# A change to a kernel

A Trainium2 kernel in Tile. Each change is traced through the code before it is run; then its result is given, and at the end why.

## The inputs

From the reference program:

~~~python
D_MODEL = 1024
BATCH = 1
SEQ = 2048
DEPTH = 1
D_MIX = D_MODEL
DN_WIDTH = D_MIX // 2
DN_HEAD_K = 128
DN_HEAD_V = 128
DN_HEADS = DN_WIDTH // DN_HEAD_V
CONV_WIDTH = 4
CHUNK = 64
DF_WIDTH = D_MIX - DN_WIDTH
DF_HEAD_QK = 64
DF_HEAD_V = 2 * DF_HEAD_QK
DF_HEADS = DF_WIDTH // DF_HEAD_V
Q_BLOCK = 128
EPS = 1e-6
DN_QK = DN_HEADS * DN_HEAD_K
DN_V = DN_HEADS * DN_HEAD_V
DF_QK = DF_HEADS * 2 * DF_HEAD_QK
DF_V = DF_HEADS * DF_HEAD_V
COL_SIZES = (DN_QK, DN_QK, DN_V, DN_V, DN_HEADS, DN_HEADS, DF_QK, DF_QK, DF_V, DF_V)
IN_COLS = sum(COL_SIZES)
COL_OFFSETS = tuple(int(o) for o in np.cumsum(COL_SIZES)[:-1])
kernel_name = "hybrid_gdn_diffattn_parallel_heads"
_drawn_inputs = setup_inputs
def setup_inputs(seed: int = 0) -> dict:
    key = jax.random.key(seed)
    ks = jax.random.split(key, 16)
    f32 = jnp.float32
    x = jax.random.normal(ks[0], (BATCH, SEQ, D_MODEL), f32)
    norm_gain = 1.0 + 0.05 * jax.random.normal(ks[1], (DEPTH, D_MODEL), f32)
    w_in = jax.random.normal(ks[2], (DEPTH, D_MODEL, IN_COLS), f32) * D_MODEL ** -0.5
    conv_w = jax.random.normal(ks[3], (DEPTH, CONV_WIDTH, DN_QK * 2 + DN_V), f32) * CONV_WIDTH ** -0.5
    a_log = jnp.log(jax.random.uniform(ks[4], (DEPTH, DN_HEADS), f32, 1.0, 16.0))
    dt = jnp.exp(jax.random.uniform(ks[5], (DEPTH, DN_HEADS), f32,
                                    math.log(1e-3), math.log(1e-1)))
    dt_bias = dt + jnp.log(-jnp.expm1(-dt))
    dn_out_gain = 1.0 + 0.05 * jax.random.normal(ks[6], (DEPTH, DN_HEAD_V), f32)
    q_gain = 1.0 + 0.05 * jax.random.normal(ks[7], (DEPTH, DF_HEAD_QK), f32)
    k_gain = 1.0 + 0.05 * jax.random.normal(ks[8], (DEPTH, DF_HEAD_QK), f32)
    lambda_q1 = 0.1 * jax.random.normal(ks[9], (DEPTH, DF_HEAD_QK), f32)
    lambda_k1 = 0.1 * jax.random.normal(ks[10], (DEPTH, DF_HEAD_QK), f32)
    lambda_q2 = 0.1 * jax.random.normal(ks[11], (DEPTH, DF_HEAD_QK), f32)
    lambda_k2 = 0.1 * jax.random.normal(ks[12], (DEPTH, DF_HEAD_QK), f32)
    df_out_gain = 1.0 + 0.05 * jax.random.normal(ks[13], (DEPTH, DF_HEAD_V), f32)
    w_out = jax.random.normal(ks[14], (DEPTH, D_MIX, D_MODEL), f32) * D_MIX ** -0.5
    return {"x": x, "norm_gain": norm_gain, "w_in": w_in, "conv_w": conv_w,
            "a_log": a_log, "dt_bias": dt_bias, "dn_out_gain": dn_out_gain,
            "q_gain": q_gain, "k_gain": k_gain, "lambda_q1": lambda_q1,
            "lambda_k1": lambda_k1, "lambda_q2": lambda_q2, "lambda_k2": lambda_k2,
            "df_out_gain": df_out_gain, "w_out": w_out}
def setup_inputs(seed=0):
    import zlib
    import numpy as np
    out = dict(_drawn_inputs(seed))
    spreads = {}
    factors = {'dn_out_gain': 2.958,
     'q_gain': 3.467,
     'k_gain': 3.811,
     'lambda_q1': 27.087,
     'lambda_k1': 40.67,
     'lambda_k2': 27.496,
     'df_out_gain': 3.69,
     'lambda_q2': 8.0}
    for name, (base, spread) in spreads.items():
        noise = np.random.default_rng([zlib.crc32(name.encode()), seed]).standard_normal(out[name].shape)
        drawn = base * np.exp(spread * noise) if base else spread * noise
        out[name] = __import__('jax').numpy.asarray(drawn.astype(out[name].dtype))
    for name, factor in factors.items():
        out[name] = (out[name] * factor).astype(out[name].dtype)
    return out
~~~

## The kernel

This version passes the check below. Parts that the changes do not touch are left out, as marked.

~~~python
from contextlib import ExitStack
import numpy as np
import concourse.bass as bass
import concourse.tile as tile
from concourse import mybir
from concourse.masks import make_identity
from concourse._compat import with_exitstack
F32 = mybir.dt.float32
F32R = mybir.dt.float32r
AF = mybir.ActivationFunctionType
ALU = mybir.AluOpType
AX = mybir.AxisListType
P = 128
T = 2048
D = 1024
KT = D // P
H = 4
HALF = 1024
G = 512
NCH = 4
EPS = 1e-6
LAMBDA_INIT = 0.8 - 0.6
NEG = -(2.0**100)
DOWN = 2.0**-11
C_DQ, C_DK, C_DV, C_DZ = 0, 512, 1024, 1536
C_BA = 2048
C_FQ, C_FK, C_FV, C_FZ = 2056, 2568, 3080, 3592
LD = 3
WB = 4
ORDER = ((0, 0, 1, 1), (0, 0, 1, 1))
RATE = 5.25
RATE_T = 5.25
RATE_D = 5.25
SLACK = 4
LOWER = [(h, g) for h in (0, 1, 2, 3) for g in (0, 1, 2, 3)]
LASTG = (4, 5, 6, 7)
UPPER = [(h, g) for h in (2, 3, 1) for g in (4, 5, 6, 7)] + [(0, g) for g in LASTG]
SEQ = LOWER + UPPER
HEADS = [h for h in range(4) if h != SEQ[-1][0]] + [SEQ[-1][0]]
MXB = 1
AHEAD = 3
GA = 1
QSB = 3
BESIDE = 4
ZBESIDE = 4
QKB = 5
RATE_A = 1.0
RATE_B = 1.0
RATE_C = 5.0
KB = (2, 2)
LAGX = 5
SPB = 3
WTP = 2
EP = "ep"
EPB = 1
OTB = 1
LEADS = (0.0, 0.0, 0.0)
WOR = 2
EXB = 14
WTB = 4
LEVELS = [1, 2, 4, 8, 16, 32, 64]
def level_masks():
    s = np.arange(P)[:, None]
    c = np.arange(P)[None, :]
    m = [((s // (2 * b) == c // (2 * b)) & (s // b % 2 == 0) & (c // b % 2 == 1)) for b in LEVELS]
    return np.ascontiguousarray(np.stack(m, 1).astype(np.float32))
def f(ap):
    return ap.bitcast(F32)
@with_exitstack
def hybrid_kernel(
    ctx: ExitStack,
    tc: tile.TileContext,
    x: bass.AP,
    norm_gain: bass.AP,
    w_in: bass.AP,
    conv_w: bass.AP,
    a_log: bass.AP,
    dt_bias: bass.AP,
    dn_out_gain: bass.AP,
    q_gain: bass.AP,
    k_gain: bass.AP,
# ... lines 82 to 89 left out
):
    nc = tc.nc
    V, A, PL, SY = nc.vector, nc.scalar, nc.gpsimd, nc.sync
    last = [None]
    class Recorder:
        def matmul(self, *a, **k):
            last[0] = nc.tensor.matmul(*a, **k)
        def transpose(self, *a, **k):
            last[0] = nc.tensor.transpose(*a, **k)
    PE = Recorder()
    def mingle(a, b, rate, slack=0, drain=True):
        credit = 0.0
        steps = [None] * (slack + 1)
        done = object()
        while a or (b and drain):
            last[0] = None
            r = next(a, done) if a else "wait"
            if last[0]:
                steps = steps[1:] + last
            step = steps[0]
            credit = rate[0] if r else credit + rate[0]
            q = None
            while b and (credit > 0 or not a) and not q:
                with tc.issue_after(step.ins) if step else ExitStack():
                    q = next(b, done)
                credit -= 1.0
            assert not (r == "wait" and q == "wait"), "stuck"
            a = None if r is done else a
            b = None if q is done else b
# ... lines 119 to 123 left out
    const = ctx.enter_context(tc.tile_pool(name="const", bufs=1))
    dram = ctx.enter_context(tc.tile_pool(name="dram", bufs=1, space=bass.MemoryType.DRAM))
    p1 = ExitStack()
    pg = ExitStack()
    PSUM = bass.MemoryType.PSUM
    psf = p1.enter_context(tc.tile_pool(name="psf", bufs=1, space=PSUM))
    def qt_(name):
        return psf.tile([P, NCH, P], F32, tag="qt", name=name, bufs=1)
    def pj(name):
        return psf.tile([P, G], F32, tag="pj", name=name, bufs=2)
    def bc(ap, shape):
        return ap.broadcast_to(shape)
    kst_d = [dram.tile([2, P, T], F32, name=f"kst_d{h}") for h in range(H)]
    qst_d = [dram.tile([2, P, T], F32, name=f"qst_d{h}") for h in range(H)]
    v_d = [dram.tile([T, 2 * P], F32, name=f"v_d{h}") for h in range(2)]
    z_d = [dram.tile([P, T], F32, name=f"z_d{h}") for h in range(H)]
    mx_d = [[dram.tile([2, 8, P, G], F32, name=f"mx_d{g}")] for g in range(T // G)]
    zdn_d = [dram.tile([P, T], F32, name=f"zdn_d{h}") for h in range(H)]
    part_d = [dram.tile([P, D], F32, name=f"part_d{i}") for i in range(T // P)]
    gc_d = [dram.tile([H, 8, P], F32, name=f"gc_d{i}") for i in range(2)]
    xp = p1.enter_context(tc.tile_pool(name="xp", bufs=1))
    wp = p1.enter_context(tc.tile_pool(name="wp", bufs=2))
    fp = p1.enter_context(tc.tile_pool(name="fp", bufs=1))
    gp = pg.enter_context(tc.tile_pool(name="gp", bufs=1, side="right"))
    psg = pg.enter_context(tc.tile_pool(name="psg", bufs=1, space=PSUM, side="right"))
    mhalf = const.tile([P, 16], F32, name="mhalf")
    V.memset(mhalf, -0.5)
    xts = {}
    evacuated = [None]
    normed = [None]
    ngt = fp.tile([8, P], F32, tag="cy", name="ngt", bufs=2)
    def load_x(g):
        parts = []
        for jp in range(2):
            ssx = xp.tile([P, 2, 2], F32, tag="ssx", name="ssx", bufs=2)
            xt = []
            for j in range(2):
                t0 = (4 * g + 2 * jp + j) * P
                name = f"xt{g}_{2 * jp + j}"
                if g == 1:
                    tag = ("l_qTe", "l_AT", "l_kd", "l_Ub")[2 * jp + j]
                    ts = [gp.tile([P, D // 2], F32, tag=tag, name=f"{name}{i}", bufs=3) for i in range(2)]
                elif g == 0 and jp == 0:
                    ts = [gp.tile([P, D // 2], F32, tag=f"u{j}_{i}", name=f"{name}{i}") for i in "bc"]
                elif jp == 0:
                    ts = [wp.tile([P, 4 * 264], F32, tag="ld", name=name, bufs=LD)[:, :D]]
                else:
                    ts = [gp.tile([P, D], F32, tag="kq", name=name, bufs=2)]
                w = D // len(ts)
                for i, t in enumerate(ts):
                    SY.dma_start(out=t, in_=xd[t0 : t0 + P, i * w : (i + 1) * w])
                    if t0 == 0 and i == 0:
                        SY.dma_start(out=ngt, in_=norm_gain[0].rearrange("(a b) -> a b", b=P))
                    sq = fp.tile([P, w], F32, tag="hl", name="xsq", bufs=2)
                    A.activation(sq, t, AF.Square, accum_out=ssx[:, j, i : i + 1])
                if len(ts) == 2:
                    V.tensor_tensor(ssx[:, j, 0:1], ssx[:, j, 0:1], ssx[:, j, 1:2], op=ALU.add)
                xt.append(ts)
            r = xp.tile([P, 2], F32, tag="rx", name="rx", bufs=2)
            for js in (slice(0, 1), slice(1, 2)) if g == 0 else (slice(0, 2),):
                V.tensor_scalar(r[:, js], ssx[:, js, 0], 1.0 / D, EPS, op0=ALU.mult, op1=ALU.add)
                normed[0] = PL.tensor_tensor(r[:, js], r[:, js], mhalf[:, js], op=ALU.pow)
                for j in range(js.start, js.stop):
                    for t in xt[j]:
                        V.tensor_scalar(t, t, r[:, j : j + 1], None, op0=ALU.mult)
            parts.append(xt)
        xts[g] = parts
    load_x(0)
    ident = const.tile([P, P], F32, name="ident")
    make_identity(nc, ident)
    identr = const.tile([P, P], F32R, name="identr")
    V.tensor_copy(identr, ident)
    ones = const.tile([P, P], F32, name="ones")
    V.memset(ones, 1.0)
    utri = const.tile([P, P], F32, name="utri")
    PL.affine_select(utri, ones, pattern=[[1, P]], compare_op=ALU.is_ge, fill=0.0, base=0, channel_multiplier=-1)
    lmask = const.tile([P, 7, P], F32, name="lmask")
    ab = const.tile([P, 2, H], F32, name="ab")
    nea = const.tile([P, H], F32, name="nea")
    dtb = ab[:, 1, :]
    lv = const.tile([P, 1], F32, name="lv")
    ngp = qt_("ngp")
    PE.transpose(ngp[:, 0, 0:8], ngt, ident[0:8, 0:8])
    ngain = const.tile([P, 8], F32, name="ngain")
    V.tensor_copy(ngain, ngp[:, 0, 0:8])
    cc = const.tile([P, 60], F32, name="cc")
    convc = cc[:, 8:56].rearrange("p (j a) -> p j a", a=12)
    kg = cc[:, 57:58]
    qg = const.tile([P, 1], F32, name="qg")
    dng = const.tile([P, 1], F32, name="dng")
    dfg = const.tile([P, 1], F32, name="dfg")
    carry = const.tile([P, 12, 3], F32, name="carry")
    V.memset(carry, 0.0)
    def tmp(i, n):
        return gp.tile([P, NCH, P], F32, tag=f"u{i}_a", name=f"tmp{i}").rearrange("p a b -> p (a b)")[:, :n]
    def late_constants():
        crow = tmp(0, P)[0:60]
        V.memset(crow[0:8], 0.0)
        SY.dma_start(out=crow[8:56], in_=conv_w[0].rearrange("j (a b) -> (j a) b", b=P))
        for i in range(2):
            SY.dma_start(out=crow[56:57, 64 * i : 64 * i + 64], in_=q_gain)
            SY.dma_start(out=crow[57:58, 64 * i : 64 * i + 64], in_=k_gain)
        SY.dma_start(out=crow[58:59], in_=dn_out_gain)
        SY.dma_start(out=crow[59:60], in_=df_out_gain)
        ccp = qt_("ccp")
        PE.transpose(ccp[:, 0, 0:60], crow, ident[0:60, 0:60])
        V.tensor_copy(cc, ccp[:, 0, 0:60])
        V.tensor_scalar(qg, cc[:, 56:57], 0.125, None, op0=ALU.mult)
        V.tensor_scalar(dng, cc[:, 58:59], 0.5, None, op0=ALU.mult)
        V.tensor_scalar(dfg, cc[:, 59:60], 0.5 * (1.0 - LAMBDA_INIT) / DOWN * 2.0**9, None, op0=ALU.mult)
        PL.dma_start(out=ab[:, 0, :], in_=a_log[0].partition_broadcast(P))
        PL.dma_start(out=ab[:, 1, :], in_=dt_bias[0].partition_broadcast(P))
        lams = tmp(1, 512)
        lamt = lams[:, 0:256].rearrange("p (a b) -> p a b", b=64)
        for i, a in enumerate((lambda_q1, lambda_k1, lambda_q2, lambda_k2)):
            PL.dma_start(out=lamt[:, i, :], in_=a[0].partition_broadcast(P))
        PL.dma_start(out=lmask, in_=masks)
        lamp = lams[:, 256:384].rearrange("p (a b) -> p a b", b=64)
        V.tensor_tensor(lamp, lamt[:, 0::2, :], lamt[:, 1::2, :], op=ALU.mult)
        V.tensor_reduce(lams[:, 384:386], lamp, axis=AX.X, op=ALU.add)
        lame = lams[:, 386:388]
        A.activation(lame, lams[:, 384:386], AF.Exp)
        V.scalar_tensor_tensor(lv, lame[:, 1:2], -LAMBDA_INIT, lame[:, 0:1], op0=ALU.add, op1=ALU.subtract)
        A.activation(nea, ab[:, 0, :], AF.Exp)
        V.tensor_scalar(nea, nea, -1.0, None, op0=ALU.mult)
    def ua(gg, name, dt=F32):
        return psg.tile([P, NCH, P], dt, tag=f"ua{gg}", name=name, bufs=1)
    xhl = {}
    def prologue(g):
        xh = xp.tile([P, KT, G], F32R, tag="xh", name=f"xh{g}", bufs=2)
        xl = xp.tile([P, KT, G], F32R, tag="xl", name=f"xl{g}", bufs=2)
        for jp, xt in enumerate(xts.pop(g)):
            cs = slice(2 * jp * P, 2 * (jp + 1) * P)
            for k2 in range(KT // 2):
                if g == 1 or (g == 0 and k2 > 1):
                    tp = ua(k2 % 2, "xtp") if (k2 + jp) % 2 else psg.tile([P, NCH, P], F32, tag="op", name="xtp", bufs=2)
# ... lines 260 to 263 left out
                for kk in range(2):
                    k = 2 * k2 + kk
                    for j in range(2):
                        n = KT // len(xt[j])
                        PE.transpose(tp[:, 2 * kk + j, :], xt[j][k // n][:, k % n * P : (k % n + 1) * P], ident)
                for kk in range(2):
                    k = 2 * k2 + kk
                    tpf = tp[:, 2 * kk : 2 * kk + 2, :].rearrange("p a b -> p (a b)")
                    evacuated[0] = A.activation(xh[:, k, cs], tpf, AF.Copy, scale=ngain[:, k : k + 1])
                    V.scalar_tensor_tensor(xl[:, k, cs], tpf, ngain[:, k : k + 1], f(xh[:, k, cs]), op0=ALU.mult, op1=ALU.subtract)
                yield
        xhl[g] = (xh, xl)
    def load_w(segs, name):
        n = sum(c for _, c in segs)
        w = []
        for kh in range(2):
            raw = wp.tile([P, 4 * 264], F32, tag="ld", name=f"wr_{name}", bufs=LD).rearrange("p (k c) -> p k c", k=4)
            o = 0
            for c0, c in segs:
                SY.dma_start(out=raw[:, :, o : o + c], in_=wd[:, 4 * kh : 4 * kh + 4, c0 : c0 + c])
                o += c
            for k2 in range(2):
                hi = wp.tile([P, 2, 264], F32R, tag="whi", name=f"wh_{name}", bufs=WB)
                lo = wp.tile([P, 2, 264], F32R, tag="wlo", name=f"wl_{name}", bufs=WB)
                rw = raw[:, 2 * k2 : 2 * k2 + 2, :n]
                A.copy(hi[:, :, :n], rw)
                PL.tensor_tensor(lo[:, :, :n], rw, f(hi[:, :, :n]), op=ALU.subtract)
                w.append((hi, lo))
        return w
    def proj_ct(w, c0, g):
# ... lines 294 to 325 left out
    def token_scalars(hf, ba):
        S3 = [P, H, 8]
        def t(name):
            return gp.tile(S3, F32, tag=f"ts_{name}", name=f"ts_{name}{hf}", bufs=2 if name in ("beta", "edk") else 1)
        beta = t("beta")
        A.activation(beta, ba[:, 0:4, :], AF.Tanh, scale=0.5)
        V.tensor_scalar(beta, beta, 0.5, 0.5, op0=ALU.mult, op1=ALU.add)
        y = t("y")
        V.tensor_tensor(y, ba[:, 4:8, :], bc(dtb.unsqueeze(2), S3), op=ALU.add)
# ... lines 335 to 338 left out
        V.tensor_scalar(s, e, 2.0, None, op0=ALU.add)
        V.reciprocal(s, s)
        V.tensor_tensor(s, s, e, op=ALU.mult)
        s2 = t("s2")
        V.tensor_tensor(s2, s, s, op=ALU.mult)
# ... lines 344 to 348 left out
        V.tensor_tensor(pl, pl, s, op=ALU.mult)
        V.scalar_tensor_tensor(y, y, 0.0, pl, op0=ALU.max, op1=ALU.add)
        V.tensor_tensor(y, y, bc(nea.unsqueeze(2), S3), op=ALU.mult)
# ... lines 352 to 355 left out
        gcl = gp.tile([P, 2, H, 8], F32, tag="ts_gcl", name=f"ts_gcl{hf}", bufs=2)
        V.tensor_copy(gcl.rearrange("p i a b -> p (i a b)"), gp_ps[:, 0:64])
        gc = gcl[:, 0]
        eg = gp.tile([P, 2, H, 8], F32, tag="ts_eg", name=f"ts_eg{hf}", bufs=2)
        A.activation(eg, gcl, AF.Exp)
        edk = t("edk")
        V.tensor_tensor(edk, gcl[:, 1], gc, op=ALU.subtract)
        A.activation(edk, edk, AF.Exp)
        gt = qt_("gctp")
        PE.transpose(gt[0:32, 0, :], gc.rearrange("p a b -> p (a b)"), ident)
        gts = fp.tile([32, P], F32, tag="qksq", name="gts", bufs=1)
        V.tensor_copy(gts, gt[0:32, 0, :])
        SY.dma_start(out=gc_d[hf].rearrange("a b c -> (a b) c"), in_=gts)
        sc[hf] = dict(beta=beta, gc=gc, egc=eg[:, 0], egl=eg[:, 1], edk=edk)
    def beside(a, b, n=BESIDE):
        i = 0
        while True:
            try:
                yield next(a)
            except StopIteration as e:
                return e.value
            i += 1
            if b and i % n == 0 and next(b, 1) is None:
                yield
    def df_qk(w, n, h, hf, between=None):
        o0 = n - 2 * P
        ba = None
        if o0:
            ba = gp.tile([P, 8, 8], F32, tag="ba", name=f"ba{hf}", bufs=2)
        for gg in range(2):
# ... lines 386 to 388 left out
            ss = fp.tile([P, NCH, 4], F32, tag="qkss", name="qkss", bufs=2)
            for j in range(NCH):
                tt = 8 * hf + 4 * gg + j
                o = yield from beside(proj_nat(w, n, tt), between if not gg and j else None)
                if o0:
                    V.tensor_copy(ba[:, :, 4 * gg + j], o[:, 0:o0])
                raw = fp.tile([P, 2 * P], F32, tag="qkraw", name="qkraw", bufs=QKB)
                A.copy(raw, o[:, o0:n])
                sq = fp.tile([P, 2 * P], F32, tag="qksq", name="qksq", bufs=1)
                PL.tensor_tensor(sq, raw, raw, op=ALU.mult)
                V.tensor_reduce(ss[:, j, :], sq.rearrange("p (a b) -> p a b", b=64), axis=AX.X, op=ALU.add)
                raws.append(raw)
            V.tensor_scalar(ss, ss, 1.0 / 64, EPS, op0=ALU.mult, op1=ALU.add)
            r = fp.tile([P, NCH, 4], F32, tag="qkr", name="qkr", bufs=2)
            PL.tensor_tensor(r, ss, mhalf.rearrange("p (a b) -> p a b", b=4), op=ALU.pow)
            for j in range(NCH):
                rv = raws[j].rearrange("p (a b) -> p a b", b=64)
                V.tensor_tensor(rv, rv, bc(r[:, j].unsqueeze(2), [P, 4, 64]), op=ALU.mult)
            tok = slice((2 * hf + gg) * G, (2 * hf + gg + 1) * G)
            for i, (gain, dst) in enumerate(((qg, qst_d[h]), (kg, kst_d[h]))):
                tp = qt_("qktp")
                for j in range(NCH):
                    PE.transpose(tp[:, j, :], raws[j][:, i * P : (i + 1) * P], ident)
                tpf = tp.rearrange("p a b -> p (a b)")
                hl = fp.tile([P, 2, G], F32R, tag="hl", name="qkhl", bufs=2)
                A.activation(hl[:, 0, :], tpf, AF.Copy, scale=gain)
                V.scalar_tensor_tensor(hl[:, 1, :], tpf, gain, f(hl[:, 0, :]), op0=ALU.mult, op1=ALU.subtract)
                SY.dma_start(out=dst[:, :, tok].rearrange("q c t -> c q t"), in_=f(hl))
                yield
        if o0:
            token_scalars(hf, ba)
    def df_v(w, pr, hf):
        for gg in range(2):
            for j2 in range(2):
                vs = fp.tile([P, 2, 2 * P], F32, tag="hl", name="vs", bufs=2)
                for j in range(2):
                    o = yield from proj_nat(w, 2 * P, 8 * hf + 4 * gg + 2 * j2 + j)
                    A.mul(vs[:, j, :], o, DOWN)
                t0 = (2 * hf + gg) * G + 2 * j2 * P
                SY.dma_start(out=v_d[pr][t0 : t0 + 2 * P, :].rearrange("(j p) c -> p j c", p=P), in_=vs)
    def silu2(dst, src):
        A.activation(dst, src, AF.Tanh, scale=0.5)
        V.scalar_tensor_tensor(dst, dst, 1.0, src, op0=ALU.add, op1=ALU.mult)
    def gate(w, c0, dst, g, between=None):
        zz = fp.tile([P, G], F32, tag="cy", name="zz", bufs=2)
        o = yield from beside(proj_ct(w, c0, g), between, ZBESIDE)
        silu2(zz, o)
        SY.dma_start(out=dst[:, g * G : (g + 1) * G], in_=zz)
    ahead = {}
    def df_z(w, pr, hf):
        for gg in range(2):
            between = None
            if pr and hf == 0:
                if gg == 0:
                    load_x(2)
                else:
                    ahead[2] = between = prologue(2)
            for hh in range(2):
                yield from gate(w, hh * P, z_d[2 * pr + hh], 2 * hf + gg, between)
    units = {}
    state = []
    for h in range(H):
        state.append(gp.tile([P, P], F32, tag=f"state{h}", name=f"state{h}", bufs=2))
        V.memset(state[h], 0.0)
    def conv(o, idx, dst):
        raw = gp.tile([P, G + 4], F32, tag="craw", name="craw", bufs=2)
        PL.tensor_copy(raw[:, 0:3], carry[:, idx, :])
        A.copy(raw[:, 3 : 3 + G], o)
        PL.tensor_copy(carry[:, idx, :], raw[:, G : G + 3])
        y = fp.tile([P, G], F32, tag="cy", name="cy", bufs=2)
        V.tensor_scalar(y, raw[:, 0:G], convc[:, 0, idx : idx + 1], None, op0=ALU.mult)
        for j in range(1, 4):
            V.scalar_tensor_tensor(y, raw[:, j : j + G], convc[:, j, idx : idx + 1], y, op0=ALU.mult, op1=ALU.add)
        silu2(dst, y.rearrange("p (a b) -> p a b", b=P))
    def dn_proj(hf, h, wqk, wvz):
        gs = (2 * hf, 2 * hf + 1)
        for g in gs:
            units[h, g] = dict(
                kq=gp.tile([P, NCH, 2, P], F32, tag="kq", name="kq", bufs=2),
                vT=gp.tile([P, NCH, P], F32, tag="vT", name="vT", bufs=2),
# ... lines 469 to 472 left out
                dst = u["vT"] if i == 8 else u["kq"][:, :, 0 if i == 4 else 1, :]
                o = yield from proj_ct(w, c0, g)
                conv(o, i + h, dst)
        for g in gs:
            yield from gate(wvz, P, zdn_d[h], g)
        ready[0] += 2
    S4 = [P, NCH, P]
    def lockstep(*gens):
        gens = list(gens)
        while gens:
            gens = [x for x in gens if next(x, 1) is None]
    ready = [0]
    passed = [0]
    solved = [0]
    scanned = [0]
    def gdn_unit(h, g):
        u = units.pop((h, g))
        hf, gg = g // 2, g % 2
        kq, vT = u["kq"], u["vT"]
        s = {k: a[:, h, 4 * gg : 4 * gg + 4] for k, a in sc[hf].items()}
        def t(tag, name, dt=F32, shape=S4):
            return gp.tile(shape, dt, tag=f"u{gg}_{tag}", name=f"u{gg}_{name}")
        def live(name):
            return gp.tile(S4, F32, tag=f"l_{name}", name=f"{name}{gg}", bufs=3)
        gcr = t("a", "gcr")
        SY.dma_start(
            out=gcr.rearrange("p a b -> p (a b)"),
            in_=gc_d[hf][h, 4 * gg : 4 * gg + 4, :].rearrange("a b -> (a b)").partition_broadcast(P),
        )
        egr = t("b", "egr")
        A.activation(egr, gcr, AF.Exp)
        qTe = live("qTe")
        PL.tensor_tensor(qTe, kq[:, :, 1, :], egr, op=ALU.mult)
        df = t("c", "df")
        V.tensor_tensor(df, gcr, bc(s["gc"].unsqueeze(2), S4), op=ALU.subtract)
        PL.affine_select(df, df, pattern=[[0, NCH], [1, P]], compare_op=ALU.is_ge, fill=NEG, base=0, channel_multiplier=-1)
        AT = live("AT")
        A.activation(AT, df, AF.Exp)
# ... lines 511 to 514 left out
        for i in range(2):
            nat = ua(gg, "knp" if i == 0 else "qnp")
            for j in range(NCH):
                PE.transpose(nat[:, j, :], kq[:, j, i, :], ident)
            sq = t("e", "sq")
            for j in range(NCH):
                A.activation(sq[:, j], nat[:, j], AF.Square, accum_out=ssn[:, i, j : j + 1])
            if i == 0:
                V.tensor_tensor(Kg, nat, bc(s["egc"].unsqueeze(2), S4), op=ALU.mult)
                V.tensor_tensor(kd, nat, bc(s["edk"].unsqueeze(2), S4), op=ALU.mult)
            yield
        V.tensor_scalar(ssn, ssn, 4.0 * EPS, None, op0=ALU.add)
        rr = t("rr", "rr", shape=[P, 2, NCH])
        PL.tensor_tensor(rr, ssn, mhalf[:, 0:8].rearrange("p (a b) -> p a b", a=2), op=ALU.pow)
        rk = rr[:, 0, :]
        b = gp.tile([P, NCH], F32, tag="l_b", name="b", bufs=3)
        V.tensor_tensor(b, rk, rk, op=ALU.mult)
        V.tensor_tensor(b, b, s["beta"], op=ALU.mult)
        rqs = gp.tile([P, NCH], F32, tag="l_rqs", name="rqs", bufs=3)
# ... lines 534 to 536 left out
        V.tensor_scalar(rki, rki, 0.5, None, op0=ALU.mult)
        vn = ua(gg, "vnp")
        for j in range(NCH):
            PE.transpose(vn[:, j, :], vT[:, j, :], ident)
        Vr = t("Vr", "Vr")
        V.tensor_tensor(Vr, vn, bc(rki.unsqueeze(2), S4), op=ALU.mult)
        U = t("d", "U")
        PL.tensor_tensor(U, AT, bc(b.unsqueeze(2), S4), op=ALU.mult)
        PL.affine_select(U, U, pattern=[[0, NCH], [1, P]], compare_op=ALU.is_ge, fill=0.0, base=-1, channel_multiplier=-1)
        yield
        for j2 in range(2):
            gq = ua(gg, "gqp").rearrange("p (a i) b -> p a i b", i=2)
            for j in range(2):
                jj = 2 * j2 + j
                PE.matmul(gq[:, j], lhsT=kq[:, jj, 0, :], rhs=kq[:, jj], start=True, stop=True)
            cs = slice(2 * j2, 2 * j2 + 2)
            V.tensor_tensor(U[:, cs], gq[:, :, 0, :], U[:, cs], op=ALU.mult)
            V.tensor_tensor(AT[:, cs], gq[:, :, 1, :], AT[:, cs], op=ALU.mult)
            yield
        passed[0] += 1
        lp = ua(gg, "lp")
        for j in range(NCH):
            PE.transpose(lp[:, j, :], U[:, j, :], ident)
        idb = bc(ident.unsqueeze(1), S4)
        L = t("a", "L")
        V.tensor_tensor(L, lp, idb, op=ALU.add)
        Lr = t("b", "Lr", F32R)
        A.copy(Lr, L)
        def lm(i):
            return bc(lmask[:, i, :].unsqueeze(1), S4)
        n0 = t("e", "n0")
        PL.tensor_tensor(n0, U, lm(0), op=ALU.mult)
        N = t("c", "N", F32R)
        PL.tensor_tensor(N, idb, n0, op=ALU.subtract)
        def transposed(N):
            tp = ua(gg, "tp", F32R)
            for j in range(NCH):
                PE.transpose(tp[:, j, :], N[:, j, :], identr)
            TT = t("d", "TT", F32R)
            A.copy(TT, f(tp))
            return TT
        TT = transposed(N)
        yield
        for i in range(1, 7):
            def odd(a):
                return a.rearrange("p j (m two b) -> p j m two b", two=2, b=LEVELS[i])[:, :, :, 1, :]
            def blocks(a):
                return a.rearrange("p j (m b) -> p j m b", b=LEVELS[i])
            No = odd(N)
            HC = P // 2
            xp_ = ua(gg, "xp")[:, :, :HC]
            for j in range(NCH):
                PE.matmul(xp_[:, j, :], lhsT=Lr[:, j, :], rhs=No[:, j], start=True, stop=True)
            X = t("e", "X", F32R)[:, :, :HC]
            V.tensor_tensor(blocks(X), blocks(xp_), odd(lm(i)), op=ALU.mult)
            yield
            np_ = ua(gg, "np")[:, :, :HC]
            for j in range(NCH):
                PE.matmul(np_[:, j, :], lhsT=TT[:, j, :], rhs=X[:, j, :], start=True, stop=True)
            V.tensor_tensor(No, f(No), blocks(np_), op=ALU.subtract)
            yield
            TT = transposed(N)
# ... lines 599 to 602 left out
        R = t("e", "R", F32R)
        V.tensor_tensor(R, idb, rp, op=ALU.subtract)
        yield
        cp = ua(gg, "cp")
        for j in range(NCH):
            PE.matmul(cp[:, j, :], lhsT=TT[:, j, :], rhs=R[:, j, :], start=True, stop=True)
        NF = t("a", "NF")
        V.tensor_tensor(NF, f(N), cp, op=ALU.add)
        yield
        wp_ = ua(gg, "wp")
# ... lines 613 to 619 left out
        Ub = live("Ub")
        V.tensor_tensor(Ub, ubp, bc(b.unsqueeze(2), S4), op=ALU.mult)
        u.update(Ub=Ub, nw=nw, kd=kd, qTe=qTe, AT=AT, b=b, egl=s["egl"], rqs=rqs)
        units[h, g] = u
        solved[0] += 1
        yield
    def gdn_scan(h, g):
        if 1:
            u = units.pop((h, g))
            b = u["b"]
            zl = gp.tile([P, G], F32, tag="zl", name="zl", bufs=1)
            SY.dma_start(out=zl, in_=zdn_d[h][:, g * G : (g + 1) * G])
            op = psg.tile(S4, F32, tag="op", name="op", bufs=2)
            for j in range(NCH):
                S = state[h]
                ysp = psg.tile([P, 2, P], F32, tag="ysp", name="ysp", bufs=1)
                PE.matmul(ysp[:, 0, :], lhsT=u["nw"][:, j, :], rhs=S, start=True, stop=True)
                yield
                y = gp.tile([P, P], F32, tag="y", name="y", bufs=2)
                V.scalar_tensor_tensor(y, ysp[:, 0, :], b[:, j : j + 1], u["Ub"][:, j, :], op0=ALU.mult, op1=ALU.add)
                PE.matmul(ysp[:, 1, :], lhsT=u["kd"][:, j, :], rhs=y, start=True, stop=True)
                S2 = gp.tile([P, P], F32, tag=f"state{h}", name=f"state{h}", bufs=2)
                V.scalar_tensor_tensor(S2, S, u["egl"][:, j : j + 1], ysp[:, 1, :], op0=ALU.mult, op1=ALU.add)
                PE.matmul(op[:, j, :], lhsT=u["qTe"][:, j, :], rhs=S, start=True, stop=False)
                PE.matmul(op[:, j, :], lhsT=u["AT"][:, j, :], rhs=y, start=False, stop=True)
                state[h] = S2
                yield
            rqs = u["rqs"]
            so = gp.tile([P, NCH], F32, tag="so", name="so", bufs=2)
            on = gp.tile(S4, F32, tag="on", name="on", bufs=1)
# ... lines 650 to 652 left out
            V.tensor_tensor(so, so, rqs, op=ALU.mult)
            V.tensor_scalar(so, so, 1.0 / P, EPS, op0=ALU.mult, op1=ALU.add)
            fo = gp.tile([P, NCH], F32, tag="fo", name="fo", bufs=2)
            PL.tensor_tensor(fo, so, mhalf[:, :NCH], op=ALU.pow)
            V.tensor_tensor(fo, fo, rqs, op=ALU.mult)
            V.tensor_tensor(on, op, bc(fo.unsqueeze(2), S4), op=ALU.mult)
            yield
            otp = psg.tile(S4, F32, tag="op", name="otp", bufs=2)
            for j in range(NCH):
                PE.transpose(otp[:, j, :], on[:, j, :], ident)
            mixed_out(otp.rearrange("p a b -> p (a b)"), dng, zl, g, h, gp, G, 0)
            scanned[0] += 1
            yield
    def mixed_out(src, gain, zz, g, c, pool, n, off, keep=False):
        hi, lo = (pool.tile([P, n], F32R, tag=t, name=t, bufs=MXB if pool is ap else 1) for t in ("mxh", "mxl"))
        V.scalar_tensor_tensor(zz, src, gain, zz, op0=ALU.mult, op1=ALU.mult)
        A.copy(hi, zz)
        PL.tensor_tensor(lo, zz, f(hi), op=ALU.subtract)
        if keep:
            return hi, lo
        for q, t in enumerate((hi, lo)):
            SY.dma_start(out=mx_d[g][0][q, c, :, off : off + n], in_=f(t))
    def qk_segs(h):
        if h == 0:
            return [(C_BA, 8 + P), (C_FK, P)]
        return [(C_FQ + h * P, P), (C_FK + h * P, P)]
    def qk_chunk(hf, h, between=None, w=None):
        segs = qk_segs(h)
        w = w or load_w(segs, f"fqk{h}_{hf}")
        yield from df_qk(w, sum(c for _, c in segs), h, hf, between)
    def dn_chunks(hf, h):
        wqk = load_w([(C_DQ + h * P, P), (C_DK + h * P, P)], f"dqk{h}_{hf}")
        wvz = load_w([(C_DV + h * P, P), (C_DZ + h * P, P)], f"dvz{h}_{hf}")
        yield from dn_proj(hf, h, wqk, wvz)
    def v_chunk(hf, pr):
        yield from df_v(load_w([(C_FV + pr * 2 * P, 2 * P)], f"fv{pr}_{hf}"), pr, hf)
    def z_chunk(hf, pr):
        yield from df_z(load_w([(C_FZ + pr * 2 * P, 2 * P)], f"fz{pr}_{hf}"), pr, hf)
    pace = [RATE]
    def feed():
        for hf in range(2):
# ... lines 694 to 707 left out
            for h in range(H):
# ... lines 709 to 712 left out
                while passed[0] < ready[0]:
                    yield "wait"
                yield from dn_chunks(hf, h)
            if hf:
# ... lines 717 to 719 left out
    def gdn():
        def chain(gg):
            for hf in range(2):
                for h in range(H):
                    n = 8 * hf + 2 * h + gg
                    while ready[0] <= n or scanned[0] < n - 2:
                        yield "wait"
                    yield from gdn_unit(h, 2 * hf + gg)
        def scans():
            for hf in range(2):
                for h in range(H):
                    for gg in range(2):
                        n = 8 * hf + 2 * h + gg
                        while (h, 2 * hf + gg) not in units or "Ub" not in units[h, 2 * hf + gg]:
                            yield "wait"
                        yield from gdn_scan(h, 2 * hf + gg)
        live = [chain(0), chain(1), scans()]
        while live:
# ... lines 738 to 745 left out
            if idle and live:
                yield "wait"
    psa = ap = pso = kp = op_ = None
    def open_early():
        nonlocal pso, kp, op_
        p1.close()
        pso = ctx.enter_context(tc.tile_pool(name="pso", bufs=1, space=PSUM, reuse_waits="tile"))
        op_ = ctx.enter_context(tc.tile_pool(name="op", bufs=1, reuse_waits="tile"))
        kp = ctx.enter_context(tc.tile_pool(name="kp", bufs=1, reuse_waits="tile"))
    def open_late():
        nonlocal psa, ap
        pg.close()
        psa = ctx.enter_context(tc.tile_pool(name="psa", bufs=1, space=PSUM, reuse_waits="tile"))
        ap = ctx.enter_context(tc.tile_pool(name="ap", bufs=2, reuse_waits="tile"))
    def bank(tag, name, bufs, shape=S4):
        return psa.tile(shape, F32, tag=tag, name=name, bufs=bufs)
    scored = [False]
    turns = [0]
    def turn():
        turns[0] += 1
        return turns[0] % 2
    kst, vv = {}, {}
    def load_k(h, hf):
        cs = slice(hf * HALF, (hf + 1) * HALF)
        for m in range(2):
            k = kp.tile([P, HALF], F32R, tag=f"k{hf}", name=f"k{hf}", bufs=2 * KB[hf])
            for q in range(2):
                SY.dma_start(out=f(k[64 * q : 64 * q + 64]), in_=kst_d[h][q, 64 * m : 64 * m + 64, cs])
            kst[h, m, hf] = k
    def load_v(h, hf):
        cs = slice(hf * HALF, (hf + 1) * HALF)
        v = ap.tile([P, 8, P], F32, tag=f"v{hf}", name=f"v{hf}", bufs=KB[hf])
        SY.dma_start(out=v, in_=v_d[h // 2][cs, (h % 2) * P : (h % 2 + 1) * P].rearrange("(b p) c -> p b c", p=P))
        vv[h, hf] = v
    def load_group(h, g):
        c = dict(h=h, g=g, wt={})
        cs = slice(2 * g * P, 2 * (g + 1) * P)
        c["qs"] = qs = kp.tile([P, 2, 2, 2 * P], F32R, tag="qs", name="qs", bufs=QSB)
# ... lines 784 to 789 left out
        c["zz"] = zz = kp.tile([P, 2 * P], F32, tag="azz", name="azz", bufs=QSB)
        SY.dma_start(out=zz, in_=z_d[h][:, cs])
        c["rs"] = kp.tile([P, 2, 2], F32, tag="rs", name="rs", bufs=5)
        return c
    def scores(c, qt):
        n = (2 * c["g"] + qt + 1) * P
        npc = (n + G - 1) // G
        nm = ap.tile([P, 2, 4], F32, tag="nm", name="nm", bufs=3)
        ss = ap.tile([P, 2, 4], F32, tag="ss", name="ss", bufs=3)
        c["ex"] = ex = {}
        for pi in range(npc):
            k0 = pi * G
            w = min(G, n - k0)
            for m in range(2):
# ... lines 804 to 817 left out
                e = ap.tile([P, G], F32, tag="ex", name="ex", bufs=EXB)
# ... lines 819 to 821 left out
        al = ap.tile([P, 2, 4], F32, tag="al", name="al", bufs=3)
        S3 = [P, 2, npc]
        if npc > 1:
            nmin = ap.tile([P, 2], F32, tag="nmin", name="nmin", bufs=3)
# ... lines 826 to 831 left out
    def factors(c, qt, npc):
        al, ss = c["al"], c["ss"]
        cf = ap.tile([P, 5], F32, tag="cf", name="cf", bufs=3)
        if npc > 1:
            st = ap.tile([P, 2], F32, tag="st", name="st", bufs=3)
# ... lines 837 to 845 left out
    def values(c, qt):
# ... lines 847 to 852 left out
        for pi in range(npc):
            w = min(G, n - pi * G)
            nbk = w // P
            if pi not in wt:
                wt[pi] = ap.tile([P, 4, 2 * P], F32, tag="wt", name="wt", bufs=WTB)
# ... lines 858 to 886 left out
    def pv(c, oT, pi, nblk):
        for j in range(4 * pi, min(4 * pi + 4, nblk)):
            c0 = P if j == nblk - 1 else 0
            PE.matmul(
                oT[:, c0:],
                lhsT=vv[c["h"], j // 8][:, j % 8, :],
                rhs=c["wt"][pi][:, j % 4, c0:],
                start=(j == 0),
                stop=(j == nblk - 1),
            )
    mixed = [0] * 8
    kept = {}
    def epilogue(c):
        oT = c["oT"]
        rs = c["rs"][:, :, 0]
        ob = ap.tile([P, 2 * P], F32, tag="ob", name="ob", bufs=1)
# ... lines 903 to 907 left out
        cl = ap.tile(S3, F32, tag="cl", name="cl", bufs=1)
        V.tensor_scalar(cl, onp, 2.0**60, -(2.0**60), op0=ALU.min, op1=ALU.max)
        so = ap.tile([P, 2], F32, tag="aso", name="aso", bufs=2)
        sq = ap.tile([P, 2], F32, tag="asq", name="asq", bufs=2)
# ... lines 912 to 914 left out
        ok = ap.tile([P, 2], F32, tag="aok", name="aok", bufs=2)
        V.scalar_tensor_tensor(ok, sq, 2.0**88, rs, op0=ALU.is_lt, op1=ALU.mult)
        PL.tensor_scalar(so, sq, 2.0**87, 2.0**33, op0=ALU.min, op1=ALU.mult)
        PL.tensor_scalar(so, so, EPS, 1.0, op0=ALU.add, op1=ALU.mult)
        fo = ap.tile([P, 2], F32, tag="afo", name="afo", bufs=2)
        PL.tensor_tensor(fo, so, mhalf[:, :2], op=ALU.pow)
        V.tensor_tensor(fo, fo, ok, op=ALU.mult)
        on = ap.tile(S3, F32, tag="aon", name="aon", bufs=1)
        V.tensor_tensor(on, onp, bc(fo.unsqueeze(2), S3), op=ALU.mult)
# ... lines 924 to 935 left out
    def prefetch(i, j):
        for n, (h, g) in enumerate(SEQ[:i]):
            for hf in range(g // 4 + 1):
                if n >= len(groups) and h not in have[hf][-KB[hf] :]:
                    have[hf].append(h)
                    load_k(h, hf)
                    if ap:
                        load_v(h, hf)
        for h, g in SEQ[len(groups) : j]:
            groups.append(load_group(h, g))
    def attention():
        before = after = None
        for hf in range(2):
# ... lines 949 to 962 left out
    def abreast(*streams):
        live = [[x[0], x[1], 0, lead] for x, lead in zip(streams, LEADS) if x]
        while live:
            x = min(live, key=lambda x: (x[2] + 0.5) / x[1] - x[3])
            x[2] += 1
            if next(x[0], 1):
                live.remove(x)
            else:
                yield
    def load_wout(half):
        wo = {}
        for ch in range(2):
            wo[ch] = hi, lo = [op_.tile([P, KT // 2, G], F32R, tag=f"wo{i}{ch}", name=f"wo{i}{ch}") for i in range(2)]
            for k in range(KT // 2):
                raw = op_.tile([P, G], F32, tag="wor", name="wor", bufs=WOR)
                SY.dma_start(out=raw, in_=wod[:, half * KT // 2 + k, ch * G : (ch + 1) * G])
                A.copy(hi[:, k, :], raw)
                PL.tensor_tensor(lo[:, k, :], raw, f(hi[:, k, :]), op=ALU.subtract)
                yield
        return wo
    spare = [0]
    def obank():
        spare[0] += scored[0]
        if spare[0] % 4:
            return bank("sp", "outp", SPB, [P, G])
        return pso.tile([P, G], F32, tag="outp", name="outp", bufs=1)
# ... lines 989 to 1004 left out
    def load_mixed(half, tt):
        mt = op_.tile([P, 2, H, P], F32R, tag="mt", name="mt", bufs=2)
        n = H - 1 if half and tt // 2 in LASTG else H
        k0 = min(HEADS[:n])
        for q in range(2):
            src = mx_d[tt // 4][0][q, half * H + k0 : half * H + k0 + n, :, (tt % 4) * P : (tt % 4 + 1) * P]
            SY.dma_start(out=f(mt[:, q, k0 : k0 + n]), in_=src.rearrange("k p t -> p k t"))
        return mt
    def load_rest(tt, cs, pool, tags, n):
        rows = slice(tt * P, (tt + 1) * P)
        xr, xq = (pool.tile([P, G], F32, tag=t, name="xr", bufs=n) for t in tags)
        SY.dma_start(out=xr, in_=xd[rows, cs])
        SY.dma_start(out=xq, in_=part_d[tt][:, cs])
        PL.tensor_tensor(xr, xr, xq, op=ALU.add)
        return xr
    def result(tt, cs, xr, o):
        V.tensor_tensor(xr, xr, o, op=ALU.add)
        SY.dma_start(out=outd[tt * P : (tt + 1) * P, cs], in_=xr)
    CS = [slice(ch * G, (ch + 1) * G) for ch in range(2)]
    def out_half(half, tt, wo):
        mt = load_mixed(half, tt)
        for ch in range(2):
            if half:
                xr = load_rest(tt, CS[ch], op_, ("xr", "xq"), 2)
                while mixed[tt // 2] < H:
                    yield "wait"
            else:
                xr = op_.tile([P, G], F32, tag="xr", name="xr", bufs=2)
# ... lines 1033 to 1038 left out
            else:
                A.copy(xr, o)
                SY.dma_start(out=part_d[tt][:, CS[ch]], in_=xr)
    def out_last(wo):
        g = SEQ[-1][1]
        parts = []
        for tt in (2 * g, 2 * g + 1):
            mt = load_mixed(1, tt)
            for ch in range(2):
                xr = load_rest(tt, CS[ch], ap, ("ex", "ex"), EXB)
                o = obank()
                parts.append((ch, tt, xr, o))
                yield from share(1, tt, o, wo[ch], mt, HEADS[:-1])
        while mixed[g] < H:
            yield "wait"
        for ch, tt, xr, o in parts:
            yield from share(1, tt, o, wo[ch], None, HEADS[-1:])
            result(tt, CS[ch], xr, o)
    def behind():
# ... lines 1058 to 1061 left out
        zero = kp.tile([P, P], F32, tag="azz", name="zero", bufs=QSB)
        V.memset(zero, 0.0)
        cmask = kp.tile([P, P], F32R, name="cmask", bufs=1)
        PL.affine_select(cmask, zero, pattern=[[-1, P]], compare_op=ALU.is_ge, fill=NEG, base=0, channel_multiplier=1)
        prefetch(1, 2)
        wo = yield from load_wout(0)
        for tt in range(T // P):
            while scanned[0] < (2 * H if tt < 8 else 4 * H - (tt < 12)):
                yield "wait"
            yield from out_half(0, tt, wo)
        wo = yield from load_wout(1)
        pace[0] = RATE_B
        order = []
        for h, g in SEQ[::-1]:
            if g not in order:
                order.insert(0, g)
        for g in order[:-1]:
            while mixed[g] < H - (g in LASTG):
                yield "wait"
            if g in LASTG:
                pace[0] = RATE_C
            for tt in (2 * g, 2 * g + 1):
                yield from out_half(1, tt, wo)
        while not scored[0]:
            yield "wait"
        yield from out_last(wo)
    cmask = None
    b = mingle(gdn(), behind(), pace, SLACK, drain=False)
    while op_ is None:
        next(b)
    open_late()
    pace[0] = RATE_A
    mingle(attention(), b, pace)
_INS = [
    "x", "norm_gain", "w_in", "conv_w", "a_log", "dt_bias", "dn_out_gain", "q_gain", "k_gain",
    "lambda_q1", "lambda_k1", "lambda_q2", "lambda_k2", "df_out_gain", "w_out",
]
def build(arrays):
    import concourse.bacc as _bacc
    nc = _bacc.Bacc("TRN2", target_bir_lowering=False, num_devices=1)
    args = []
    for name, a in arrays.items():
        args.append(nc.dram_tensor(name, a.shape, mybir.dt.from_np(a.dtype), kind="ExternalInput").ap())
    args.append(nc.dram_tensor("out_0_dram", (1, T, D), F32, kind="ExternalOutput").ap())
    with tile.TileContext(nc, schedule_with_timeline_sim=True) as tc:
        hybrid_kernel(tc, *args)
    return nc
def kernel(**inputs):
    from concourse.bass_utils import run_bass_kernel_spmd as _run
    arrays = {f"in_{n}_dram": np.ascontiguousarray(inputs[n]) for n in _INS}
    arrays["in_masks_dram"] = level_masks()
    nc = build(arrays)
    r = _run(nc, [arrays], core_ids=[0])
    return r.results[0]["out_0_dram"]
~~~

## The check

Each version is built for the chip and then run in the instruction-level simulator with its race detector on. The run must end, and the outputs must be finite and agree with the reference within bounds. A version can fail by a data race, a semaphore race, a deadlock, NaN or inf, wrong values, a read of memory that it has not written, or a refusal by the build. The simulator fills memory that was never written with NaN and refuses most reads of bytes that still belong to an earlier tile. Tile gives a tile its slot at its first write; tiles of one tag take their slots in the order in which the code first writes them, while other ready work may be reordered; a deadlock over slots is found when the kernel is built.

## Change 1, to the kernel above

~~~diff
--- before.py
+++ after.py
@@ -58,11 +58,14 @@
 WOR = 2
 EXB = 14
 WTB = 4
-LEVELS = [1, 2, 4, 8, 16, 32, 64]
+B0 = 16
+NB = P // B0
+LEVELS = [16, 32, 64]
 def level_masks():
     s = np.arange(P)[:, None]
     c = np.arange(P)[None, :]
     m = [((s // (2 * b) == c // (2 * b)) & (s // b % 2 == 0) & (c // b % 2 == 1)) for b in LEVELS]
+    m.append((s // B0 == c // B0) & (s <= c))
     return np.ascontiguousarray(np.stack(m, 1).astype(np.float32))
 def f(ap):
     return ap.bitcast(F32)
@@ -140,6 +143,8 @@
     mx_d = [[dram.tile([2, 8, P, G], F32, name=f"mx_d{g}")] for g in range(T // G)]
     zdn_d = [dram.tile([P, T], F32, name=f"zdn_d{h}") for h in range(H)]
     part_d = [dram.tile([P, D], F32, name=f"part_d{i}") for i in range(T // P)]
+    u_d = [dram.tile([NCH, NB * (B0 * P + B0)], F32, name=f"u_d{i}") for i in range(2)]
+    ub_d = [dram.tile([NCH, NB, B0 * B0], F32, name=f"ub_d{i}") for i in range(2)]
     gc_d = [dram.tile([H, 8, P], F32, name=f"gc_d{i}") for i in range(2)]
     xp = p1.enter_context(tc.tile_pool(name="xp", bufs=1))
     wp = p1.enter_context(tc.tile_pool(name="wp", bufs=2))
@@ -197,11 +202,13 @@
     V.memset(ones, 1.0)
     utri = const.tile([P, P], F32, name="utri")
     PL.affine_select(utri, ones, pattern=[[1, P]], compare_op=ALU.is_ge, fill=0.0, base=0, channel_multiplier=-1)
-    lmask = const.tile([P, 7, P], F32, name="lmask")
+    lmask = const.tile([P, len(LEVELS) + 1, P], F32, name="lmask")
+    ic16 = const.tile([P, B0], F32, name="ic16")
     ab = const.tile([P, 2, H], F32, name="ab")
     nea = const.tile([P, H], F32, name="nea")
     dtb = ab[:, 1, :]
     lv = const.tile([P, 1], F32, name="lv")
+    V.tensor_reduce(ic16, ident.rearrange("p (r c) -> p c r", c=B0), axis=AX.X, op=ALU.add)
     ngp = qt_("ngp")
     PE.transpose(ngp[:, 0, 0:8], ngt, ident[0:8, 0:8])
     ngain = const.tile([P, 8], F32, name="ngain")
@@ -485,6 +492,7 @@
     passed = [0]
     solved = [0]
     scanned = [0]
+    pairs = {}
     def gdn_unit(h, g):
         u = units.pop((h, g))
         hf, gg = g // 2, g % 2
@@ -554,6 +562,18 @@
             V.tensor_tensor(AT[:, cs], gq[:, :, 1, :], AT[:, cs], op=ALU.mult)
             yield
         passed[0] += 1
+        pair = pairs.setdefault((h, hf), dict(n=0))
+        if "U" not in pair:
+            pair["U"] = gp.tile([P, 2, NCH, B0 * B0], F32, tag="Ub16", name="Ub16")
+        SY.dma_start(out=u_d[gg][:, : P * P].rearrange("j (s c) -> s j c", c=P), in_=U)
+        diag = u_d[gg].rearrange("j (r q) -> j r q", r=NB)[:, :, : B0 * P].rearrange("j r (s c) -> j r s c", c=P)
+        for j in range(NCH):
+            SY.dma_start(out=ub_d[gg][j].rearrange("r (s c) -> r s c", c=B0), in_=diag[j, :, :, :B0])
+        for r in range(NB):
+            SY.dma_start(
+                out=pair["U"][r * B0 : (r + 1) * B0, gg],
+                in_=ub_d[gg][:, r, :].partition_broadcast(B0),
+            )
         lp = ua(gg, "lp")
         for j in range(NCH):
             PE.transpose(lp[:, j, :], U[:, j, :], ident)
@@ -562,12 +582,31 @@
         V.tensor_tensor(L, lp, idb, op=ALU.add)
         Lr = t("b", "Lr", F32R)
         A.copy(Lr, L)
+        pair["n"] += 1
+        yield
         def lm(i):
             return bc(lmask[:, i, :].unsqueeze(1), S4)
-        n0 = t("e", "n0")
-        PL.tensor_tensor(n0, U, lm(0), op=ALU.mult)
+        if pair["n"] == 2:
+            ub = pair["U"].rearrange("p g j (k c) -> p (g j) k c", c=B0)
+            nb = pair["N"] = gp.tile([P, 2 * NCH, B0], F32, tag="Nb16", name="Nb16")
+            V.tensor_copy(nb, bc(ic16.unsqueeze(1), [P, 2 * NCH, B0]))
+            for k in range(B0 - 1):
+                S = [P, 2 * NCH, B0 - 1 - k]
+                x = gp.tile([P, 2 * NCH, B0 - 1], F32, tag="x16", name="x16", bufs=1)[:, :, : B0 - 1 - k]
+                V.tensor_tensor(x, ub[:, :, k, k + 1 :], bc(nb[:, :, k : k + 1], S), op=ALU.mult)
+                V.tensor_tensor(nb[:, :, k + 1 :], nb[:, :, k + 1 :], x, op=ALU.subtract)
+                if k % 3 == 2:
+                    yield
+        while "N" not in pair:
+            yield "wait"
         N = t("c", "N", F32R)
-        PL.tensor_tensor(N, idb, n0, op=ALU.subtract)
+        S5 = [P, NCH, NB, B0]
+        PL.tensor_tensor(
+            N.rearrange("p j (r c) -> p j r c", c=B0),
+            bc(pair["N"][:, gg * NCH : (gg + 1) * NCH].unsqueeze(2), S5),
+            bc(lmask[:, len(LEVELS), :].rearrange("p (r c) -> p r c", c=B0).unsqueeze(1), S5),
+            op=ALU.mult,
+        )
         def transposed(N):
             tp = ua(gg, "tp", F32R)
             for j in range(NCH):
@@ -577,7 +616,7 @@
             return TT
         TT = transposed(N)
         yield
-        for i in range(1, 7):
+        for i in range(len(LEVELS)):
             def odd(a):
                 return a.rearrange("p j (m two b) -> p j m two b", two=2, b=LEVELS[i])[:, :, :, 1, :]
             def blocks(a):
@@ -1098,7 +1137,7 @@
 ]
 def build(arrays):
     import concourse.bacc as _bacc
-    nc = _bacc.Bacc("TRN2", target_bir_lowering=False, num_devices=1)
+    nc = _bacc.Bacc("TRN2", target_bir_lowering=False, num_devices=1, dynamic_dma_scratch_size=8192)
     args = []
     for name, a in arrays.items():
         args.append(nc.dram_tensor(name, a.shape, mybir.dt.from_np(a.dtype), kind="ExternalInput").ap())
~~~

### Trace

1. Hunks in order.
 - `LEVELS = [16, 32, 64]`; `level_masks` appends a fourth mask: same 16-block and `s <= c`.
 - DRAM `u_d` [4, 16512] and `ub_d` [4, 8, 256], two of each.
 - `lmask` becomes [P, 4, P]; new `ic16` [P, 16], filled by a VectorE reduce of `ident`.
 - `pairs = {}`, shared by all units.
 - `gdn_unit`: pair tile `Ub16`; DMAs U → `u_d` → `ub_d` → `pair["U"]`.
 - `gdn_unit`: `pair["n"] += 1`, a new `yield`, a column solve in tags `Nb16` and `x16`, a wait loop, and N built from the pair result. `n0` (tag `u{gg}_e`) goes.
 - The level loop runs over 3 levels.
 - `dynamic_dma_scratch_size=8192`.

2. Masks. `level_masks` stacks 3+1 arrays into [128, 4, 128], the shape of `lmask`. `lm(0..2)` are levels 16, 32, 64, and `lmask[:, 3]` is the block mask. The loop `range(len(LEVELS))` uses i = 0, 1, 2 in both `lm(i)` and `LEVELS[i]`, so index and level agree.

3. Diagonal extraction. Row r of the view has pitch 16·128+16 = 2064, so (r, s, c) sits at 2064r + 128s + c = 128(16r+s) + 16r + c, which is U[16r+s, 16r+c]. First: r=0, s=c=0 gives 0. Middle: r=3, s=2, c=5 gives 6453 = 50·128 + 53. Last: r=7, s=c=15 gives 14448+1920+15 = 16383. The write covers 0..16383, so nothing unwritten is read even though the buffer has 16512 elements. `ub_d[gg][:, r, :]` is [4, 256], broadcast to 16 partitions as [16, 4, 256], and the destination `pair["U"][16r:16r+16, gg]` has that shape. Partitions stay in dim 0, as the Trainium skill's SBUF page demands. These are tile accesses, and Tile orders RAW and WAR on them.

4. Arithmetic. `ic16[p, c]` sums `ident[p, 16r+c]` over r, so it is 1 where p % 16 == c. For k = 0 the slice `ub[:, :, 0, 1:]` is [P, 8, 15], x is [P, 8, 15] and `nb[:, :, 1:]` is [P, 8, 15]. At k = 7 the width is 8; at k = 14 it is 1. Column c ends as I[s,c] − Σ_{k<c} N[s,k]U[k,c], the inverse of the unit upper block. The masked expansion places it on the diagonal block of each row. The old code started from I − U on 2-blocks and merged upward; the new one starts at 16 and merges 16, 32, 64. The values fit.

5. Operands. The expansion is on GpSimd, all in SBUF: output [P, 4, 8, 16], one input with a zero step over r and the other with a zero step over j. That is one partition dim and three free dims, fitting the 4-D pattern. No PSUM operand appears. `ic16` reads `ident` after `make_identity` and the earlier copy into `identr`; its writer precedes its first reader.

6. Space. Added per partition: `Ub16` 2·4·256·4 = 8192 B, `Nb16` 512 B, `x16` 480 B, `ic16` 64 B. Freed: `lmask` 3·512 = 1536 B and the scratch 8192 B, if the default is the 16 KiB that the Trainium skill's SBUF page gives as the descriptor carveout. The sum does not grow beyond padding. GpSimd DMAs are the few in `late_constants`; the new ones go through `SY`.

7. Tag `u{gg}_e` loses `n0`; X takes it afterwards. Tag `u{gg}_d` holds U, then TT: U's readers now include the DMA to `u_d`, and TT is written only after U is released. The chain U → DMA → `pair["U"]` → N → TT does not need TT first, so there is no cycle here.

8. Who computes the pair? The code is `pair["n"] += 1`, `yield`, then `if pair["n"] == 2:`. The test is made after the yield, on a shared counter. Question: can both units see 2?
 - Chain 0, h=0: n = 0, gate `ready[0] <= 0 or scanned[0] < -2`.
 - Chain 1, h=0: n = 1, gate `ready[0] <= 1 or scanned[0] < -1`.
 - `ready[0] += 2` opens both gates at once. The printed body yields equally often for gg = 0 and 1.
 - The lines that step `live` are left out. If each chain in `live = [chain(0), chain(1), scans()]` is stepped once per round, unit 0 sets n = 1 and yields, and unit 1 sets n = 2 and yields.
 - Unit 0 resumes, sees 2 and enters; unit 1 resumes, also sees 2 and enters. A start offset of less than one round gives the same, since the partner increments before the first resumes.

9. Consequence of both entering. Unit 0 takes `nb` = Nb16 #1, writes it, does k = 0, 1, 2, then yields (`k % 3 == 2`). Unit 1 takes Nb16 #2, overwrites `pair["N"]`, writes #2, and does its own k = 0, 1, 2. Then unit 0 does k = 3 with a new `x16`. `Nb16` has no `bufs` argument and pool `gp` has `bufs=1`; `x16` has `bufs=1`.
 - The first write of Nb16 #2 needs #1 released, which needs unit 0's last access, the subtract at k = 14.
 - Unit 0's k = 3 multiply writes the `x16` tile that follows unit 1's k = 0, 1, 2 tiles of that tag.
 - Unit 1's k = 0 multiply reads Nb16 #2.

 So #2 waits for unit 0's k = 3..14, which wait by tag order for unit 1's x tiles, which wait for #2. Reordering other ready work does not break it.

10. Does some line keep the second unit out? `while "N" not in pair` comes after the block, and `if "U" not in pair` guards only the input tile. No "already computed" test stands before `pair["N"] = gp.tile(...)`. For later heads the gates `scanned[0] < n - 2` differ by one scan, so the chains may be far enough apart for one to see 1 and wait; the first pair has no such stagger in the printed gates.

11. Can the Python-level wait stall? A unit that saw 1 yields "wait" until its partner sets N. The partner's gate needs `scanned[0] >= n - 1` in terms of the first unit's n, meaning units through n−2, all independent of the waiting one. That wait ends.

12. Weighing. The data path, shapes, space and masks hold. The fault met first is the doubled solve in the first pair: a slot cycle over `Nb16` and `x16`, found at build. It rests on `live` being stepped in turn, which unseen lines decide, though equal yields and equal opening make it the likely case. Forecast: deadlock.

Verdict before the run: it deadlocks (chance of passing: 24 in 100).

### Result

The version deadlocked.

~~~text
DeadlockException: Deadlock detected!
Tile Nb16_1513 (needed by I-1514, InstTensorCopy from kernel.py::592) is waiting for a slot of tag 'Nb16' (without tag= or offset=, a tile's tag is its name) of pool 'gp' (bufs=1); all of that tag's slots are held by Nb16_1494.
Tile zl_2288 (needed by I-2289, InstDMACopy from kernel.py::670) is waiting for a slot of tag 'zl' (without tag= or offset=, a tile's tag is its name) of pool 'gp' (bufs=1); all of that tag's slots are held by zl_2153.
Tile wh_dvz1_0_1752 (needed by I-1754, InstTensorCopy from kernel.py::296) is waiting for a slot of tag 'whi' of pool 'wp' (bufs=4); all of that tag's slots are held by wh_dqk1_0_1730, wh_dqk1_0_1734, wh_dqk1_0_1741, wh_dqk1_0_1745.
Tile wr_fqk2_0_2321 (needed by I-2322, InstDMACopy from kernel.py::290) is waiting for a slot of tag 'ld' of pool 'wp' (bufs=3); all of that tag's slots are held by wr_dvz1_0_1749, wr_dvz1_0_1760, wr_fqk2_0_2310.
If the tiles on a line above must be live at the same time, raise bufs= for their tag or give some of them another tag.
  line 1152, in kernel: nc = build(arrays)
  line 1145, in build: with tile.TileContext(nc, schedule_with_timeline_sim=True) as tc:
~~~

## Trying a fix

Steps 8 to 10 found it: both units see `pair["n"] == 2` after the yield. `Nb16_1513` is the second solve's tile, needed by I-1514, while `Nb16_1494` holds the only slot. The solver must be chosen before the yield and its result published when complete.

~~~diff
--- before.py
+++ after.py
@@ -584,10 +584,11 @@
         A.copy(Lr, L)
         pair["n"] += 1
+        solver = pair["n"] == 2
         yield
         def lm(i):
             return bc(lmask[:, i, :].unsqueeze(1), S4)
-        if pair["n"] == 2:
+        if solver:
             ub = pair["U"].rearrange("p g j (k c) -> p (g j) k c", c=B0)
-            nb = pair["N"] = gp.tile([P, 2 * NCH, B0], F32, tag="Nb16", name="Nb16")
+            nb = gp.tile([P, 2 * NCH, B0], F32, tag="Nb16", name="Nb16")
             V.tensor_copy(nb, bc(ic16.unsqueeze(1), [P, 2 * NCH, B0]))
             for k in range(B0 - 1):
@@ -598,4 +599,5 @@
                 if k % 3 == 2:
                     yield
+            pair["N"] = nb
         while "N" not in pair:
             yield "wait"
~~~

Only the unit that raises the count to 2 solves, so each pair has one `Nb16` and its `x16` tiles are not interleaved. The other unit waits until all 15 columns are traced and cannot read a partial result. The next pair starts its tiles after this solve, so one slot of each suffices. No space is added. The remaining risk is a fault in the DRAM path or the numerics that the deadlock hid. Chance of passing: 81 in 100.

The patched version passed the check.

The pass confirms that one solve per pair removes the slot deadlock, and that the DRAM path and the numerics hold in the check; the patched version was not run on a chip. The patch cures the fault and keeps the change. Moving `pair["N"]` below the loop was not tested alone, but the code gives its reason. With one solver and `pair["N"]` set before the loop, the other unit can pass the wait loop at one of the solver's yields. Its build of N is then traced before the later columns, so it reads the result without them.

## Why change 1 failed

A test of the shared counter picks out the unit that raised it to 2 if no `yield` stands between the increment and the test, since the counter then still holds that unit's own count; with a `yield` between, the partner can increment before the first unit resumes, and then both see 2. This follows from how Python generators run. A separate claim in `pair`, tested and set with no `yield` between, would also choose one unit, even after the `yield`. Before the change no such choice existed: each unit built its own `n0` and `N` in tags carrying its `gg`, and shared no solve tile with its partner.

On a chip. The build stops while the instructions are being ordered, so no program exists and nothing reaches a chip.

The trace in hindsight. The forecast was right, and step 8 decided it by setting the test after the `yield` against the shared counter; step 9 followed it to the slots.

Step 6 holds on its own condition: the named additions are 8192 + 512 + 480 + 64 = 9248 B and the named savings 1536 + 8192 = 9728 B, if the scratch default is the 16 KiB of the skill's carveout figure. The patched version adds no tile and passed.

Steps 8 and 12 rest on left-out stepping of `live`; the message's two `Nb16` tiles settle that both units entered the solve. The part of `x16` in step 9 is not listed there.

Step 11 asks only whether the wait of a unit that saw 1 ends, and step 12 then passes the data path. Both miss that change 1 sets `pair["N"]` before the solve, so such a unit could build N from a partial result. The build stopped before any values could show this.

To carry over. When generators share a counter and a `yield` stands between the increment and the test, check whether more than one of them can pass the test, and then whether the guarded tiles with one slot can be live twice. Where one generator's result is handed to another, check also that it is published only when it is complete.
